# A change to a kernel

A Trainium2 kernel in Tile. Each change is traced through the code before it is run; then its result is given, and at the end why.

## The inputs

From the reference program:

~~~python
D_MODEL = 1024
BATCH = 1
SEQ = 1024
DEPTH = 1
GRID_W = 64
CTX_LEN = 256
HEAD_DIM = 64
NA_HEADS = 8
NA_WIDTH = NA_HEADS * HEAD_DIM
NA_WIN_H = 8
NA_WIN_W = 16
HY_WIDTH = D_MODEL // 2
HY_ORDER = 2
HY_SHORT = 3
HY_EMB = 33
HY_BANDS = (HY_EMB - 1) // 2
HY_FFN = 64
HY_FAST_DECAY = 0.3
HY_SLOW_DECAY = 1.5
HY_TARGET = 1e-2
HY_FILTER_SCALE = 0.008
HY_PROJ = (HY_ORDER + 1) * HY_WIDTH
FFN_HIDDEN = -(-(8 * D_MODEL) // (3 * 256)) * 256
N_MOD = 6
ROPE_THETA = 10000.0
RMS_EPS = 1e-6
NEG_INF = -1e30
IN_SPLITS = (NA_WIDTH, 2 * NA_WIDTH, 3 * NA_WIDTH, 3 * NA_WIDTH + HY_WIDTH,
             3 * NA_WIDTH + 2 * HY_WIDTH, 3 * NA_WIDTH + HY_PROJ, 3 * NA_WIDTH + HY_PROJ + D_MODEL)
IN_WIDTH = 3 * NA_WIDTH + HY_PROJ + 2 * D_MODEL
kernel_name = 'hybrid_na_hyena_dit_block'
_drawn_inputs = setup_inputs
def setup_inputs(seed: int = 0) -> dict:
    key = jax.random.key(seed)
    ks = jax.random.split(key, 32)
    f32 = jnp.float32
    def nrm(k, shape, scale):
        return jax.random.normal(k, shape, f32) * scale
    return {
        'x': nrm(ks[0], (BATCH, SEQ, D_MODEL), 1.0),
        'c': nrm(ks[1], (BATCH, D_MODEL), 1.0),
        'ctx': nrm(ks[2], (BATCH, CTX_LEN, D_MODEL), 1.0),
        'c_ctx': nrm(ks[3], (D_MODEL,), 1.0),
        'w_ada': nrm(ks[4], (DEPTH, D_MODEL, N_MOD * D_MODEL), D_MODEL ** -0.5),
        'b_ada': nrm(ks[5], (DEPTH, N_MOD * D_MODEL), 0.02),
        'norm1_g': 1.0 + nrm(ks[6], (DEPTH, D_MODEL), 0.02),
        'norm2_g': 1.0 + nrm(ks[7], (DEPTH, D_MODEL), 0.02),
        'w_in': nrm(ks[8], (DEPTH, D_MODEL, IN_WIDTH), D_MODEL ** -0.5),
        'na_rpb': nrm(ks[9], (DEPTH, NA_HEADS, 2 * NA_WIN_H - 1, 2 * NA_WIN_W - 1), 0.1),
        'hy_conv_w': nrm(ks[10], (DEPTH, HY_SHORT, HY_PROJ), HY_SHORT ** -0.5),
        'hy_conv_b': nrm(ks[11], (DEPTH, HY_PROJ), 0.02),
        'hy_ffn_w1': nrm(ks[12], (DEPTH, HY_EMB, HY_FFN), HY_EMB ** -0.5),
        'hy_ffn_b1': nrm(ks[13], (DEPTH, HY_FFN), 0.1),
        'hy_ffn_w2': nrm(ks[14], (DEPTH, HY_FFN, HY_FFN), HY_FFN ** -0.5),
        'hy_ffn_b2': nrm(ks[15], (DEPTH, HY_FFN), 0.1),
        'hy_sin_freq': 1.0 + nrm(ks[16], (DEPTH, HY_FFN), 0.05),
        'hy_ffn_w3': nrm(ks[17], (DEPTH, HY_FFN, 2 * HY_ORDER * HY_WIDTH), HY_FILTER_SCALE),
        'hy_bias': nrm(ks[18], (DEPTH, HY_ORDER, HY_WIDTH), 0.2),
        'w_na_o': nrm(ks[19], (DEPTH, NA_WIDTH, D_MODEL), NA_WIDTH ** -0.5),
        'w_hy_o': nrm(ks[20], (DEPTH, HY_WIDTH, D_MODEL), HY_WIDTH ** -0.5),
        'w_out': nrm(ks[21], (DEPTH, D_MODEL, D_MODEL), D_MODEL ** -0.5),
        'ffn_w1': nrm(ks[22], (DEPTH, D_MODEL, FFN_HIDDEN), D_MODEL ** -0.5),
        'ffn_w3': nrm(ks[23], (DEPTH, D_MODEL, FFN_HIDDEN), D_MODEL ** -0.5),
        'ffn_w2': nrm(ks[24], (DEPTH, FFN_HIDDEN, D_MODEL), FFN_HIDDEN ** -0.5),
        'final_g': 1.0 + nrm(ks[25], (D_MODEL,), 0.02),
    }
def setup_inputs(seed=0):
    import zlib
    import numpy as np
    out = dict(_drawn_inputs(seed))
    spreads = {}
    factors = {'norm1_g': 3.081, 'norm2_g': 6.051, 'na_rpb': 8.0, 'final_g': 2.835}
    for name, (base, spread) in spreads.items():
        noise = np.random.default_rng([zlib.crc32(name.encode()), seed]).standard_normal(out[name].shape)
        drawn = base * np.exp(spread * noise) if base else spread * noise
        out[name] = __import__('jax').numpy.asarray(drawn.astype(out[name].dtype))
    for name, factor in factors.items():
        out[name] = (out[name] * factor).astype(out[name].dtype)
    return out
~~~

## The kernel

This version passes the check below. Parts that the changes do not touch are left out, as marked.

~~~python
import math
from contextlib import ExitStack
import numpy as np
import concourse.bass as bass
import concourse.tile as tile
from concourse import mybir
from concourse.masks import make_identity
F32 = mybir.dt.float32
F32R = mybir.dt.float32r
AF = mybir.ActivationFunctionType
ALU = mybir.AluOpType
AX = mybir.AxisListType
PSUM = bass.MemoryType.PSUM
DRAM = bass.MemoryType.DRAM
P = 128
D = 1024
# ... lines 17 to 22 stand in the diff
S2 = math.sqrt(0.5)
RPB_FRONT = 144
RPB_LEN = 784
RPB_LOW = 95
RPB_WIN = 528
CBASE = (0, 8, 24, 32)
COFF = (15, 7, 7, -1)
TWO_PI = 2.0 * math.pi
C1 = 6.28125
C2 = TWO_PI - C1
MAGIC = 12582912.0
PI_LO = float(np.nextafter(np.float32(math.pi), np.float32(0)))
if PI_LO > math.pi:
    PI_LO = float(np.nextafter(np.float32(PI_LO), np.float32(0)))
def _constants():
    f32 = np.float32
# ... lines 39 to 41 left out
    fwd = np.zeros((4, P, 2, 3, P), f32)
    inv = np.zeros((4, P, 2, 3, P), f32)
    for ci, ks in enumerate(CLASSES):
        for j, kk in enumerate(ks):
# ... lines 46 to 49 left out
            fwd[ci, :, j, 0], fwd[ci, :, j, 1], fwd[ci, :, j, 2] = c, s, -s
            inv[ci, :, j, 0], inv[ci, :, j, 1], inv[ci, :, j, 2] = c.T, -s.T, s.T
    out["dft_f"], out["dft_i"] = fwd, inv
    L = T
# ... lines 54 to 59 left out
    out["feat"] = np.ascontiguousarray(np.concatenate([z.T, z[rev].T], 0))
    lo, hi = math.log(1e-2) / 1.5, math.log(1e-2) / 0.3
    deltas = np.abs(np.linspace(lo, hi, 512, dtype=f32))
    dec = np.exp((-t[:, None] * deltas[None, :]).astype(np.float64)).astype(f32) * f32(2.0 ** -10)
    drev = dec[rev].copy()
    drev[0] = 0.0
    both = np.stack([dec, drev], 1).reshape(4, 2, P, 2, 2, 256)
    out["decay"] = np.ascontiguousarray(both.transpose(4, 0, 3, 2, 1, 5)).reshape(2, 4, 2, P, 512)
    tok = np.arange(T)
    rows, cols = (tok // 64).astype(f32), (tok % 64).astype(f32)
    invf = (f32(10000.0) ** (-np.arange(16, dtype=f32) / f32(16))).astype(f32)
    cs, sn = np.zeros((P, T), f32), np.zeros((P, T), f32)
# ... lines 72 to 76 left out
    blk = lambda t: t.reshape(P, 2, 8, 4, 16).transpose(0, 1, 3, 2, 4).reshape(P, T)
# ... lines 78 to 83 left out
    for rb in range(2):
        for r in range(8):
            st = min(max(8 * rb + r - 4, 0), 8) - 4 * rb
            for k in range(12):
                if not st <= k < st + 8:
                    tab[r, 4 * rb:4 * rb + 4, k, :] = NEG
        for cb in range(4):
            for q in range(16):
                st = min(max(16 * cb + q - 8, 0), 48) - CBASE[cb]
                for k in range(32):
                    if not st <= k < st + 16:
# ... lines 95 to 98 left out
def _layout(i):
# ... lines 100 to 104 left out
    out["cc"] = C(np.stack([A("c")[0].reshape(8, P).T, A("c_ctx").reshape(8, P).T], -1))
# ... lines 106 to 108 left out
    out["ng"] = C(np.stack([A("norm1_g")[0].reshape(8, P).T, A("norm2_g")[0].reshape(8, P).T], 1))
# ... lines 110 to 124 left out
    for n, s in (("w_na_o", "wna"), ("w_hy_o", "why")):
        out[s] = C(A(n)[0].reshape(4, P, 8, P).transpose(2, 1, 0, 3)).reshape(8, P, 512)
    out["wout"] = C(A("w_out")[0].reshape(8, P, D))
    for n, s in (("ffn_w1", "w1"), ("ffn_w3", "w3")):
        out[s] = C(A(n)[0].reshape(8, P, NH, P).transpose(2, 1, 0, 3)).reshape(NH, P, D)
    out["w2"] = C(A("ffn_w2")[0].reshape(NH, P, D))
    out["fg"] = C(A("final_g")[None])
    return out
def _merged(*gens):
    live = [[g, n, 0] for g, n in gens]
    while live:
        live.sort(key=lambda e: (e[2] + 0.5) / e[1])
        e = live[0]
        try:
            n = next(e[0])
# ... lines 140 to 147 stand in the diff
class Block:
    def __init__(self, tc, a, out, dump=None):
        self.tc, self.nc, self.a, self.out = tc, tc.nc, a, out
        self.ready = {}
    def split(self, hi, lo, src):
        self.nc.scalar.copy(hi, src)
        self.nc.vector.tensor_sub(lo, src, hi.bitcast(F32))
    def weights(self, pool, src, n=D, tag="w"):
        nc = self.nc
        raw = pool.tile([P, D], F32, tag=tag + "r", name=tag + "r")[:, :n]
        nc.sync.dma_start(raw, src)
        hi = pool.tile([P, D], F32R, tag=tag + "h", name=tag + "h")[:, :n]
        lo = pool.tile([P, D], F32R, tag=tag + "l", name=tag + "l")[:, :n]
        self.split(hi, lo, raw)
        return hi, lo
    def gemm(self, ps, w, x, nk, width=512, pos=0):
        nc = self.nc
        (wh, wl), (xh, xl) = w, x
# ... lines 166 to 172 left out
    def setup(self, pool):
        nc, a = self.nc, self.a
        self.ident = pool.tile([P, P], F32, name="ident")
        make_identity(nc, self.ident)
# ... lines 177 to 193 left out
    def ada_early(self, pool, psf, ps):
        nc = self.nc
        b = pool.tile([P, 512], F32, tag="htmp", name="msb", bufs=3)
        nc.scalar.copy(b[:, 0:256], ps[:, 0:256])
        nc.vector.tensor_copy(b[:, 256:512], ps[:, 256:512])
        pt = psf.tile([P, 512], F32, tag="f", name="ada_t")
        for j in range(4):
            nc.tensor.transpose(pt[:, j * P:(j + 1) * P], b[:, j * P:(j + 1) * P], self.ident)
        v = pt.rearrange("p (k s j w) -> p s w j k", k=4, s=2, j=2)
        cols = lambda t: t.rearrange("p (j k) -> p j k", j=2)
        for w in range(2):
            sh, sc = cols(self.mod1[:, w, 1, :]), cols(self.mod1[:, w, 0, :])
            nc.vector.tensor_tensor(sh, v[:, 0, w], cols(self.bcol[:, 0, :]), op=ALU.add)
            nc.vector.tensor_tensor(sc, v[:, 1, w], cols(self.bcol[:, 1, :]), op=ALU.add)
            nc.vector.scalar_tensor_tensor(sc, sc, 1.0, cols(self.ng[:, 0, :]), op0=ALU.add, op1=ALU.mult)
# ... lines 209 to 215 left out
    def modulated(self, pool, psf, xs, n, mod, hi, lo):
        nc = self.nc
        for k in range(8):
            pt = psf.tile([P, 512], F32, tag="f", name="hT_ps")
            for j in range(n):
                nc.tensor.transpose(pt[:, j * P:(j + 1) * P], xs[j][:, k * P:(k + 1) * P], self.ident)
# ... lines 222 to 229 left out
    def hidden(self, pool, wpool, mp, hid, w3, hT, hcT, psf):
# ... lines 231 to 233 left out
        ps = psf.tile([P, 512], F32, tag="f", name="ada_ps")
        def load(j):
            x = pool.tile([P, D], F32, tag="x", name="x", bufs=10)
            nc.sync.dma_start(x, a["x"][j * P:(j + 1) * P, :] if j < 8 else a["ctx"][(j - 8) * P:(j - 7) * P, :])
            xs.append(x)
# ... lines 239 to 245 left out
        for k in range(8):
# ... lines 247 to 251 left out
            if k == 0:
                self.filter_hidden(mp, hid, psf)
            if 1 <= k < 5:
                load(k - 1)
            if k == 5:
                self.ready[4] = self.weights(wpool, a["w_in"][4])
        normed(0, 4, "rstd1")
        self.ada_early(pool, psf, ps)
        self.ready[5] = self.weights(wpool, a["w_in"][5])
        for j in range(4, 10):
            load(j)
        nc.gpsimd.dma_start(w3, a["fw3"])
        self.modulated(pool, psf, xs[0:4], 4, self.mod1[:, 0], hT[0][:, :, 0:512], hT[1][:, :, 0:512])
        normed(4, 6, "rstd1b")
        self.modulated(pool, psf, xs[4:8], 4, self.mod1[:, 0], hT[0][:, :, 512:T], hT[1][:, :, 512:T])
        self.modulated(pool, psf, xs[8:], 2, self.mod1[:, 1], hcT[0], hcT[1])
    def filter_hidden(self, pool, hid, psf):
# ... lines 269 to 271 left out
        z = pool.tile([66, T], F32, name="feat")
# ... lines 273 to 280 left out
        h1 = pool.tile([P, T], F32, name="fh1")
        for w, src, b, dst in ((w1, z, 0, h1), (w2, h1, 1, hid)):
            arg = pool.tile([P, T], F32, tag="farg", name="farg", bufs=1)
            kf = pool.tile([P, T], F32, tag="fkf", name="fkf", bufs=1)
            for h in range(2):
                sl = slice(h * 512, (h + 1) * 512)
                ps = psf.tile([P, 512], F32, tag="f", name="mlp_ps")
                nc.tensor.matmul(ps, w, src[:, sl], start=True, stop=True)
                nc.vector.tensor_scalar(arg[:, sl], ps, col[:, b:b + 1], col[:, 2:3], op0=ALU.add, op1=ALU.mult)
            nc.vector.tensor_scalar(kf, arg, 1.0 / TWO_PI, MAGIC, op0=ALU.mult, op1=ALU.add)
            nc.vector.tensor_scalar(kf, kf, MAGIC, None, op0=ALU.subtract)
            nc.vector.scalar_tensor_tensor(arg, kf, -C1, arg, op0=ALU.mult, op1=ALU.add)
            nc.vector.scalar_tensor_tensor(arg, kf, -C2, arg, op0=ALU.mult, op1=ALU.add)
            nc.vector.tensor_scalar(arg, arg, PI_LO, -PI_LO, op0=ALU.min, op1=ALU.max)
            nc.scalar.activation(dst, arg, AF.Sin)
    def filters(self, pool, psf, hid, w3):
        nc, a = self.nc, self.a
        for hf in range(2):
# ... lines 299 to 317 stand in the diff
                                               op0=ALU.mult, op1=ALU.add)
                x = pool.tile([P, 4, 2, 256], F32, tag="v8", name="fx")
                nc.vector.tensor_add(x[:, :, 0, :], v[1][:, :, 0, :], v[1][:, :, 1, :])
# ... lines 321 to 334 stand in the diff
        def level2(kappa, w):
            be = math.pi * (2 * kappa + 1) / 8
            t, g = math.tan(be), math.cos(be)
            x = pool.tile([P, 2, 2, 256], F32, tag="t4", name="x2")
            nc.vector.scalar_tensor_tensor(x[:, :, 0, :], w[:, 2:4, 1, :], t, w[:, 2:4, 0, :], op0=ALU.mult, op1=ALU.add)
            nc.vector.scalar_tensor_tensor(x[:, :, 1, :], w[:, 2:4, 0, :], -t, w[:, 2:4, 1, :], op0=ALU.mult, op1=ALU.add)
            fl = lambda u: u.rearrange("p a b c -> p (a b c)")
            for k, sg in ((kappa, g), (kappa + 4, -g)):
# ... lines 343 to 352 stand in the diff
            x = pool.tile([P, 2, 256], F32, tag="t2", name="x3", bufs=2)
            nc.vector.scalar_tensor_tensor(x[:, 0], b[:, 1, 1], t, b[:, 1, 0], op0=ALU.mult, op1=ALU.add)
# ... lines 355 to 366 stand in the diff
        nc.tensor.matmul(ps, m[:, 0], v.rearrange("p a b -> p (a b)"), start=True, stop=False)
# ... lines 368 to 374 stand in the diff
        nc.sync.dma_start(u, self.zd[o][hf])
        wp = pool.tile([P, 4, 2, 256], F32, tag="v8", name="wp")
        wm = pool.tile([P, 4, 2, 256], F32, tag="v8", name="wm")
        nc.vector.scalar_tensor_tensor(wp[:, :, 0, :], u[:, 4:8], S2, u[:, 0:4], op0=ALU.mult, op1=ALU.add)
        nc.scalar.mul(wp[:, :, 1, :], u[:, 4:8], -S2)
        nc.vector.scalar_tensor_tensor(wm[:, :, 0, :], u[:, 4:8], -S2, u[:, 0:4], op0=ALU.mult, op1=ALU.add)
        nc.scalar.mul(wm[:, :, 1, :], u[:, 4:8], S2)
        es = {}
        wk = {}
# ... lines 384 to 390 stand in the diff
                uv = us[j].rearrange("p (a b) -> p a b", a=2)
                t1 = pool.tile([P, 2, 256], F32, tag="t1", name="t1", bufs=1)
                t2 = pool.tile([P, 2, 256], F32, tag="t1b", name="t2", bufs=1)
                nc.vector.tensor_tensor(t1, uv, ks[:, 0:1, :].broadcast_to((P, 2, 256)), op=ALU.mult)
                nc.vector.tensor_tensor(t2, uv, ks[:, 1:2, :].broadcast_to((P, 2, 256)), op=ALU.mult)
# ... lines 396 to 402 stand in the diff
        def combine(ci, pb, bp):
            k = CLASSES[ci][0]
            e = pool.tile([P, 2, 2, 256], F32, tag="b", name="e", bufs=4)
            al = math.pi * (2 * k + 1) / 16
            t = math.tan(al)
            nc.vector.tensor_add(e[:, 0].rearrange("p a b -> p (a b)"), pb, bp)
            d = pool.tile([P, 2, 256], F32, tag="t2", name="d3", bufs=2)
            nc.vector.tensor_sub(d.rearrange("p a b -> p (a b)"), pb, bp)
            nc.vector.scalar_tensor_tensor(e[:, 1, 0], d[:, 1], -t, d[:, 0], op0=ALU.mult, op1=ALU.add)
            nc.vector.scalar_tensor_tensor(e[:, 1, 1], d[:, 0], t, d[:, 1], op0=ALU.mult, op1=ALU.add)
            es[k] = (e, math.cos(al))
            if ci % 2:
                kap = k - 4
                (ea, ca), (eb, cb) = es.pop(kap), es.pop(k)
                w = pool.tile([P, 4, 2, 256], F32, tag="v8", name="wk")
                d = pool.tile([P, 2, 2, 256], F32, tag="t4", name="d2")
                nc.vector.tensor_scalar_mul(ea[:, 1], ea[:, 1], ca)
                nc.vector.tensor_add(w[:, 0], ea[:, 0], eb[:, 0])
                nc.vector.tensor_sub(d[:, 0], ea[:, 0], eb[:, 0])
                nc.vector.scalar_tensor_tensor(w[:, 1], eb[:, 1], cb, ea[:, 1], op0=ALU.mult, op1=ALU.add)
                nc.vector.scalar_tensor_tensor(d[:, 1], eb[:, 1], -cb, ea[:, 1], op0=ALU.mult, op1=ALU.add)
                be = math.pi * (2 * kap + 1) / 8
                t = math.tan(be)
# ... lines 426 to 441 stand in the diff
        y = pool.tile([P, 8, 256], F32, tag="v8", name="yo")
        nc.vector.tensor_scalar_mul(w0[:, 2:4], w0[:, 2:4], c0)
        nc.vector.tensor_add(y[:, 0:2], w0[:, 0:2, 0, :], w2[:, 0:2, 0, :])
        nc.vector.scalar_tensor_tensor(y[:, 2:4], w2[:, 2:4, 0, :], c2, w0[:, 2:4, 0, :], op0=ALU.mult, op1=ALU.add)
        nc.vector.tensor_sub(fl(w0[:, 0:2]), fl(w0[:, 0:2]), fl(w2[:, 0:2]))
        nc.vector.scalar_tensor_tensor(fl(w0[:, 2:4]), fl(w2[:, 2:4]), -c2, fl(w0[:, 2:4]), op0=ALU.mult, op1=ALU.add)
        nc.vector.tensor_sub(y[:, 4:8], w0[:, :, 0, :], w0[:, :, 1, :])
        nc.vector.tensor_tensor(y[:, 0:4], y[:, 0:4], hx[:, 0:4], op=ALU.mult)
# ... lines 450 to 476 stand in the diff
            w = self.ready.pop(f)
            if i + 1 < len(chunks) and chunks[i + 1] not in self.ready:
                with self.tc.high_priority():
                    self.ready[chunks[i + 1]] = self.weights(wpool, self.a["w_in"][chunks[i + 1]])
            st = self.stg.tile([P, T], F32, tag="o", name="proj")
            ps = []
            for h in range(2):
                sl = slice(h * 512, (h + 1) * 512)
                ps.append(psg.tile([P, 512], F32, tag="g", name="in_ps"))
                self.gemm(ps[h], w, hT, 8, 512, h * 512)
                if f < 4:
                    nc.scalar.mul(st[:, sl].rearrange("p (c r i) -> p c r i", c=4, r=8),
                                  ps[h].rearrange("p (r c i) -> p c r i", r=8, c=4), 0.125)
                elif f < 12:
                    nc.scalar.copy(st[:, sl], ps[h])
                elif f < 24:
                    j = f - 12
                    c0, c1, c2, cb = (self.cw[:, j, n:n + 1] for n in range(4))
                    nc.scalar.activation(st[:, sl], ps[h], AF.Identity, bias=cb, scale=c1)
                    def tap(d0, d1, src, c):
                        nc.vector.scalar_tensor_tensor(st[:, d0:d1], src, c, st[:, d0:d1], op0=ALU.mult, op1=ALU.add)
                    if h == 0:
                        tap(1, 512, ps[0][:, 0:511], c0)
                        tap(0, 511, ps[0][:, 1:512], c2)
                    else:
                        tap(512, 513, ps[0][:, 511:512], c0)
                        tap(513, T, ps[1][:, 0:511], c0)
                        tap(511, T - 1, ps[1], c2)
# ... lines 505 to 514 stand in the diff
            elif f < 12:
                turn.append((st, 8, self.vd.rearrange("(n p) c -> p n c", p=P)[:, :, (f - 8) * P:(f - 7) * P]))
            elif f < 24:
                g, cc = j // 4, j % 4
                turn.append((st, 8, (self.zd[0] if g == 0 else self.hxd[g - 1])[cc // 2][:, :, (cc % 2) * P:(cc % 2 + 1) * P]))
            else:
                nc.gpsimd.dma_start(self.gd[f - 24], st)
            if 4 <= f < 12:
                sc = self.stg.tile([P, TC], F32, tag="oc", name="projc", bufs=1)
                nc.scalar.copy(sc, pc[:, 0:TC])
                if f < 8:
                    nc.gpsimd.dma_start(self.kcd[f - 4], sc)
                else:
                    turn.append((sc, 2, self.vcd.rearrange("(n p) c -> p n c", p=P)[:, :, (f - 8) * P:(f - 7) * P]))
            yield
    def attention(self, pool, kpool, prep, pss, pst, psy):
        nc, a = self.nc, self.a
        rope = [kpool.tile([P, T], F32, name=f"rope{j}") for j in range(4)]
        for j in range(4):
            nc.sync.dma_start(rope[j], a["rope"][j])
        hot = kpool.tile([P, P], F32R, name="hot")
        nc.gpsimd.dma_start(hot, a["hot"])
        mask = kpool.tile([P, 2, 384], F32R, name="mask")
        nc.gpsimd.dma_start(mask, a["mask"])
        vg = self.vd.rearrange("(r c) f -> r c f", c=64)
        nbias = 3
        bias = [kpool.tile([P, 640], F32, name=f"bias{i}") for i in range(nbias)]
        for b in bias:
            nc.vector.memset(b[:, 0:256], 0.0)
        swap = [i ^ 16 for i in range(32)]
        tiles = {}
        def prepare(pr):
# ... lines 547 to 555 left out
            tl["kr"] = [prep.tile([P, T], F32R, tag=n, name=n, bufs=2) for n in ("krh", "krl")]
            x = prep.tile([P, 512], F32, tag="raw", name="kcraw", bufs=3)
            nc.sync.dma_start(x[:, 0:TC], self.kcd[pr])
            tl["kc"] = [prep.tile([P, TC], F32R, tag=n, name=n, bufs=2) for n in ("kch", "kcl")]
            self.split(*tl["kc"], x[:, 0:TC])
            for h in range(2):
                sl = slice(512 * h, 512 * h + 512)
                for nm, src in (("k", self.qkd[4 + pr]), ("q", self.qkd[pr])):
                    x = prep.tile([P, 512], F32, tag="raw", name=nm + "raw", bufs=3)
                    nc.sync.dma_start(x, src[:, sl])
                    s = prep.tile([P, 512], F32, tag="shuf", name="shuf", bufs=2)
                    nc.vector.stream_shuffle(s, x, swap)
                    if nm == "q":
                        q = [prep.tile([P, 512], F32R, tag=n, name=n, bufs=3) for n in ("qh", "ql")]
                        self.split(*q, x)
                        tl["q"].append(q)
# ... lines 572 to 575 left out
                    if nm == "q":
                        q = [prep.tile([P, 512], F32R, tag=n, name=n, bufs=3) for n in ("qrh", "qrl")]
                        self.split(*q, x)
                        tl["qr"].append(q)
# ... lines 580 to 583 left out
        def scores(it, pr, rb, cb, hh):
# ... lines 585 to 593 left out
            kc = [t[b:b + 64] for t in tl["kc"]]
            ps = pss.tile([P, T], F32, tag="s", name="s_ps")
# ... lines 596 to 599 left out
            for i, (qq, kk) in enumerate(((1, 0), (0, 1), (0, 0))):
                nc.tensor.matmul(nb, qs[qq], kw[kk], start=False, stop=(i == 2))
            for i, (qq, kk) in enumerate(((1, 0), (0, 1), (0, 0))):
                nc.tensor.matmul(cx, qc[qq], kc[kk], start=(i == 0), stop=(i == 2))
# ... lines 604 to 611 left out
        def turn(pe):
            pt = pst.tile([P, T], F32, tag="t", name="pt_ps")
            for c in range(5):
                nc.tensor.transpose(pt[:, c * P:(c + 1) * P], pe[:, c * P:(c + 1) * P], self.ident)
            pts = pool.tile([P, 640], F32, tag="pts", name="pts", bufs=4)
            nc.scalar.copy(pts, pt[:, 0:640])
            return pts
        yrow = {}
        def values(pts, pr, rb, cb):
# ... lines 621 to 628 left out
            if rb == 0 and cb == 0:
                yrow[0] = pool.tile([P, T], F32, tag="yrow", name="yrow", bufs=2)
            dst = yrow[0].rearrange("p (r c) -> p r c", c=64)[:, 8 * rb:8 * rb + 8, 16 * cb:16 * cb + 16]
            nc.scalar.copy(dst, yp[:, 0:P].rearrange("p (r c) -> p r c", c=16))
# ... lines 633 to 636 left out
        yield
        one, two = {}, {}
        for it in range(len(items) + 4):
# ... lines 640 to 644 left out
            if 0 <= j < len(items):
                two[j] = turn(one.pop(j))
            j = it - 3
            if 0 <= j < len(items) and j % 2:
                values((two.pop(j - 1), two.pop(j)), *items[j][:3])
            if it % 2:
                yield
    def hyena_out(self, pool, wo, ps1):
        nc, a = self.nc, self.a
        yh = [pool.tile([P, 4, T], F32R, name=n, bufs=1) for n in ("yhh", "yhl")]
        for c in range(4):
            for h in range(2):
                sl = slice(h * 512, (h + 1) * 512)
                raw = pool.tile([P, 512], F32, tag="g", name="yhraw")
                nc.sync.dma_start(raw, self.yhd[c][:, sl])
                self.split(yh[0][:, c, sl], yh[1][:, c, sl], raw)
        yield
        for f in range(8):
            w = self.weights(wo, a["why"][f], 512, "wf")
            for h in range(2):
                sl = slice(h * 512, (h + 1) * 512)
                ps = ps1.tile([P, 512], F32, tag="f", name="hy_ps")
                self.gemm(ps, w, yh, 4, 512, h * 512)
                g = pool.tile([P, 512], F32, tag="g", name="ghy")
                nc.sync.dma_start(g, self.gd[8 + f][:, sl])
                nc.vector.tensor_tensor(g, ps, g, op=ALU.mult)
                nc.gpsimd.dma_start(self.hyd[f][:, sl], g)
                yield
    def ada_sums(self, pool):
        nc, a = self.nc, self.a
        for part in range(2, 6):
            acc = pool.tile([P, D], F32, tag="aacc", name="aacc", bufs=1)
            nc.vector.memset(acc, 0.0)
            nc.sync.dma_start(acc[0:1, :], a["b_ada"][0:1, part * D:(part + 1) * D])
            for k in range(8):
# ... lines 680 to 686 stand in the diff
        for h in range(2):
            sl = slice(h * 512, (h + 1) * 512)
            acc = pool.tile([P, 512], F32, tag="acc", name="acc")
            nc.sync.dma_start(acc, self.accd[part][:, sl])
            ps = psf.tile([P, 512], F32, tag="f", name="al_ps")
            if gate is not None:
                nc.tensor.matmul(ps, self.ones, acc, start=True, stop=True)
                nc.scalar.copy(gate[:, sl], ps)
                continue
            for k in range(4):
                nc.tensor.matmul(ps[:, 2 * k:2 * k + 2], acc[:, k * P:(k + 1) * P], self.ones[:, 0:2],
                                 start=True, stop=True)
            src = ps[:, 0:8].rearrange("p (k t) -> p k t", t=2)[:, :, 0]
            ks = slice(4 * h, 4 * h + 4)
            if part == 3:
                nc.vector.tensor_copy(self.mod2[:, 1, ks], src)
            else:
                nc.vector.scalar_tensor_tensor(self.mod2[:, 0, ks], src, 1.0, self.ng[:, 1, ks],
                                               op0=ALU.add, op1=ALU.mult)
        yield
    def run(self):
        tc, nc, a = self.tc, self.nc, self.a
        with ExitStack() as top:
            E = top.enter_context
            cpool = E(tc.tile_pool(name="const", bufs=1))
            dr = E(tc.tile_pool(name="scratch", bufs=1, space=DRAM))
            dt = lambda n, s: dr.tile(list(s), F32, name=n)
            self.spec = [[[[dt(f"spec{o}{h}{c}{j}", (P, 512)) for j in range(2)] for c in range(4)]
                          for h in range(2)] for o in range(2)]
            self.zd = [[dt(f"z{o}{h}", (P, 8, 256)) for h in range(2)] for o in range(2)]
            self.hxd = [[dt(f"hx{o}{h}", (P, 8, 256)) for h in range(2)] for o in range(2)]
            self.yhd = [dt(f"yh{c}", (P, T)) for c in range(4)]
            self.qkd = [dt(f"qk{c}", (P, T)) for c in range(8)]
            self.kcd = [dt(f"kc{c}", (P, TC)) for c in range(4)]
            self.vd = dt("vtok", (T, 512))
            self.vcd = dt("vctok", (TC, 512))
            self.yad = [dt(f"ya{c}", (P, T)) for c in range(4)]
            self.hyd = [dt(f"hyo{c}", (P, T)) for c in range(8)]
            self.accd = {j: dt(f"acc{j}", (P, D)) for j in range(2, 6)}
            self.gd = [dt(f"gate{c}", (P, T)) for c in range(16)]
            self.setup(cpool)
            with ExitStack() as s1:
                E1 = s1.enter_context
                hpool = E1(tc.tile_pool(name="hT", bufs=1))
# ... lines 731 to 737 stand in the diff
                w3 = fpool0.tile([P, D], F32, name="fw3")
                hcT = [fpool0.tile([P, 8, TC], F32R, name=n) for n in ("hcTh", "hcTl")]
                with tc.tile_pool(name="mlp", bufs=1, side="right") as mp:
                    with tc.tile_pool(name="x0", bufs=1, side="right") as xp:
                        self.hidden(xp, wpool, mp, hid, w3, hT, hcT, psf)
                self.stg = E1(tc.tile_pool(name="stg", bufs=2))
# ... lines 744 to 758 stand in the diff
                g1 = gp.tile([P, D], F32, name="g1")
                g2 = gp.tile([P, D], F32, name="g2")
                wf = E3(tc.tile_pool(name="wf", bufs=2))
                with ExitStack() as s4:
                    E4 = s4.enter_context
                    pss = E4(tc.tile_pool(name="pss", bufs=2, space=PSUM))
                    pst = E4(tc.tile_pool(name="pst", bufs=1, space=PSUM))
                    psy = E4(tc.tile_pool(name="psy", bufs=1, space=PSUM))
                    ps1 = E4(tc.tile_pool(name="ps1", bufs=1, space=PSUM))
                    kp = E4(tc.tile_pool(name="attk", bufs=1, side="right"))
                    pp = E4(tc.tile_pool(name="prep", bufs=2, side="right"))
                    ap = E4(tc.tile_pool(name="att", bufs=2))
                    hp = E4(tc.tile_pool(name="hyo", bufs=2))
                    lp = E4(tc.tile_pool(name="adal2", bufs=1))
                    def late():
                        for part, g in ((2, g1), (3, None), (4, None), (5, g2)):
                            yield from self.ada_late(lp, ps1, part, g)
                    _merge((self.attention(ap, kp, pp, pss, pst, psy), 35), (self.hyena_out(hp, wf, ps1), 17), (late(), 4))
                psf = E3(tc.tile_pool(name="psf3", bufs=8, space=PSUM))
                xpool = E3(tc.tile_pool(name="x1", bufs=1))
                x1 = [xpool.tile([P, D], F32, name=f"x1_{j}") for j in range(8)]
                with tc.tile_pool(name="w4b", bufs=3, side="right") as mp:
                    with tc.tile_pool(name="w4", bufs=2, side="right") as wp:
                        last = self.mix(wp, wf, mp, psf, g1, x1)
                    hp = E3(tc.tile_pool(name="h2", bufs=1))
                    h2 = [[hp.tile([P, 8, 512], F32R, name=f"h2{h}{n}") for n in "hl"] for h in range(2)]
                    with tc.tile_pool(name="n5", bufs=2) as np_:
                        for half in range(2):
# ... lines 787 to 789 left out
                            if half == 0:
                                self.ready["w1"] = self.weights(wf, a["w1"][0], D, "wf")
                                self.ready["w3"] = self.weights(wf, a["w3"][0], D, "wf")
                self.ffn(s3, wf, psf, g2, x1, h2)
    def mix(self, wp, wo, mp, psf, g1, x1):
        nc, a = self.nc, self.a
        ya = [wp.tile([P, 4, T], F32R, name=n, bufs=1) for n in ("yah", "yal")]
        for c in range(4):
            raw = wp.tile([P, T], F32, tag="yaraw", name="yaraw", bufs=4)
# ... lines 799 to 802 left out
        for f in range(8):
            wn = self.weights(wo, a["wna"][f], 512, "wf")
            raw = wp.tile([P, D], F32, tag="wor4", name="wor", bufs=2)
# ... lines 806 to 809 left out
            m = [mp.tile([P, T], F32R, tag=t, name=t) for t in ("mh", "ml")]
            for h in range(2):
# ... lines 812 to 814 left out
                ga = wp.tile([P, 2, 512], F32, tag="gate", name="gate")
# ... lines 816 to 820 left out
            gs.append((m, w))
# ... lines 822 to 843 left out
    def second_norm(self, np_, psf, x1, half, h2):
# ... lines 845 to 847 left out
        for jj in range(4):
            t = np_.tile([P, D], F32, tag="xn", name="xn", bufs=4)
            nc.scalar.activation(t, x1[4 * half + jj], AF.Square, accum_out=ssq[:, jj:jj + 1])
            xn.append(t)
# ... lines 852 to 855 left out
    def ffn(self, s3, wf, psf, g2, x1, h2):
        tc, nc, a = self.tc, self.nc, self.a
        wp = s3.enter_context(tc.tile_pool(name="w6", bufs=2))
        fg = wp.tile([P, D], F32, name="fg", bufs=1)
# ... lines 860 to 862 left out
        for c in range(NH):
            wa = self.ready.pop("w1", None) or self.weights(wf, a["w1"][c], D, "wf")
            wb = self.ready.pop("w3", None) or self.weights(wf, a["w3"][c], D, "wf")
            raw = wp.tile([P, D], F32, tag="w2r", name="w2r", bufs=1)
            nc.sync.dma_start(raw, a["w2"][c])
            nc.vector.tensor_tensor(raw, raw, g2, op=ALU.mult)
            w2 = [wp.tile([P, D], F32R, tag=t, name=t, bufs=G) for t in ("w2h", "w2l")]
            self.split(w2[0], w2[1], raw)
            g = [wp.tile([P, T], F32R, tag=t, name=t, bufs=G + 1) for t in ("gh", "gl")]
            for h in range(2):
# ... lines 873 to 875 left out
                pb = psf.tile([P, 512], F32, tag="f", name="b_ps")
                self.gemm(pb, wb, h2[h], 8)
                t = wp.tile([P, 512], F32, tag="silu", name="silu")
                nc.scalar.activation(t, pa, AF.Silu)
                nc.vector.tensor_tensor(t, pb, t, op=ALU.mult)
                self.split(g[0][:, sl], g[1][:, sl], t)
            gs.append((g, w2))
            if len(gs) < G:
                continue
            for j in range(8):
                self.rows(psf, x1[j], gs, j, "w2_ps")
                if c == NH - 1:
                    ssq = wp.tile([P, 1], F32, tag="ssq3", name="ssq3")
                    junk = wp.tile([P, D], F32, tag="w2r", name="junk3", bufs=1)
                    nc.scalar.activation(junk, x1[j], AF.Square, accum_out=ssq)
                    r = self.rstd(wp, ssq, 1, "rstd3")
# ... lines 892 to 896 left out
        self.pool, self.bufs = pool, bufs
    def tile(self, shape, dtype, tag, name, bufs=None):
        return self.pool.tile(shape, dtype, tag=tag, name=name, bufs=bufs or self.bufs.get(tag))
def program(nc, shapes):
    args = {n: nc.dram_tensor(f"in_{n}", s, F32, kind="ExternalInput").ap() for n, s in shapes.items()}
    out = nc.dram_tensor("out_y", (T, D), F32, kind="ExternalOutput").ap()
    with tile.TileContext(nc) as tc:
        Block(tc, args, out).run()
def kernel(**inputs):
    import concourse.bacc as bacc
    from concourse.bass_utils import run_bass_kernel_spmd
# ... lines 908 to 911 left out
    return np.asarray(r.results[0]["out_y"]).reshape(1, T, D)
~~~

## The check

Each version is built for the chip and then run in the instruction-level simulator with its race detector on. The run must end, and the outputs must be finite and agree with the reference within bounds. A version can fail by a data race, a semaphore race, a deadlock, NaN or inf, wrong values, a read of memory that it has not written, or a refusal by the build. The simulator fills memory that was never written with NaN and refuses most reads of bytes that still belong to an earlier tile. Tile gives a tile its slot at its first write; tiles of one tag take their slots in the order in which the code first writes them, while other ready work may be reordered; a deadlock over slots is found when the kernel is built.

## Change 1, to the kernel above

~~~diff
--- before.py
+++ after.py
@@ -17,6 +17,7 @@
 T = 1024
 TC = 256
 NH = 22
+SIDE = 340
 EPS = 1e-6
 NEG = -1e30
 CLASSES = ((0, 7), (4, 3), (2, 5), (6, 1))
@@ -140,8 +141,9 @@
         except StopIteration:
             live.remove(e)
             continue
-        e[2] += 1 if n is None else n
-        yield
+        n = 1 if n is None else n
+        e[2] += n
+        yield n
 def _merge(*gens):
     for _ in _merged(*gens):
         pass
@@ -299,19 +301,19 @@
             for o in range(2):
                 v = [pool.tile([P, 4, 2, 256], F32, tag="v8", name="fv") for _ in range(2)]
                 c0 = o * 512 + hf * 256
-                for n2 in range(8):
-                    if n2 % 2 == 0:
-                        for j in range(2):
-                            dec = pool.tile([P, 512], F32, tag="dec", name="dec", bufs=2)
-                            nc.sync.dma_start(dec, a["decay"][hf, n2 // 2, j])
-                            ps = psf.tile([P, 512], F32, tag="f", name="filt_ps")
-                            for n in range(2):
-                                nc.tensor.matmul(ps[:, n * 256:(n + 1) * 256],
-                                                 hid[64 * j:64 * j + 64, (n2 + n) * P:(n2 + n + 1) * P],
-                                                 w3[64 * j:64 * j + 64, c0:c0 + 256], start=True, stop=True)
-                            i = n2 % 4
-                            nc.vector.tensor_tensor(v[n2 // 4][:, i:i + 2, j, :], ps.rearrange("p (n c) -> p n c", n=2),
-                                                    dec.rearrange("p (n c) -> p n c", n=2), op=ALU.mult)
+                for n2 in range(0, 8, 2):
+                    for j in range(2):
+                        dec = pool.tile([P, 512], F32, tag="dec", name="dec", bufs=2)
+                        nc.sync.dma_start(dec, a["decay"][hf, n2 // 2, j])
+                        ps = psf.tile([P, 512], F32, tag="f", name="filt_ps")
+                        for n in range(2):
+                            nc.tensor.matmul(ps[:, n * 256:(n + 1) * 256],
+                                             hid[64 * j:64 * j + 64, (n2 + n) * P:(n2 + n + 1) * P],
+                                             w3[64 * j:64 * j + 64, c0:c0 + 256], start=True, stop=True)
+                        i = n2 % 4
+                        nc.vector.tensor_tensor(v[n2 // 4][:, i:i + 2, j, :], ps.rearrange("p (n c) -> p n c", n=2),
+                                                dec.rearrange("p (n c) -> p n c", n=2), op=ALU.mult)
+                    yield 1.3
                 b = pool.tile([1, 256], F32, tag="hb", name="hb", bufs=1)
                 nc.sync.dma_start(b, a["hbias"][0:1, o, hf, :])
                 nc.vector.scalar_tensor_tensor(v[0][0:1, 0, 0, :], b, 2.0 ** -10, v[0][0:1, 0, 0, :],
@@ -321,14 +323,18 @@
                 nc.vector.tensor_sub(x[:, :, 1, :], v[1][:, :, 1, :], v[1][:, :, 0, :])
                 fl = lambda t: t.rearrange("p a b c -> p (a b c)")
                 nc.vector.scalar_tensor_tensor(fl(v[1]), fl(x), S2, fl(v[0]), op0=ALU.mult, op1=ALU.add)
+                yield 4.6
                 nc.vector.scalar_tensor_tensor(fl(x), fl(x), -S2, fl(v[0]), op0=ALU.mult, op1=ALU.add)
-                yield
-                for ci, us in self.forward(pool, psf, v[1], x):
-                    for j in range(2):
-                        k = pool.tile([P, 512], F32, tag="ks", name="ks", bufs=3)
-                        nc.scalar.copy(k, us[j])
-                        nc.sync.dma_start(self.spec[o][hf][ci][j], k)
-                    yield
+                parts, spectra = self.forward(pool, psf, v[1], x)
+                for ci in range(5):
+                    if ci:
+                        for j, us in enumerate(spectra()):
+                            k = pool.tile([P, 512], F32, tag="ks", name="ks", bufs=3)
+                            nc.scalar.copy(k, us)
+                            nc.sync.dma_start(self.spec[o][hf][ci - 1][j], k)
+                    if ci < 4:
+                        parts()
+                        yield 5.4 if ci % 2 == 0 else 1.9
     def forward(self, pool, psf, wp, wm):
         nc = self.nc
         bs = {}
@@ -343,10 +349,13 @@
                 b = pool.tile([P, 2, 2, 256], F32, tag="b", name="b", bufs=4)
                 nc.vector.scalar_tensor_tensor(fl(b), fl(x), sg, fl(w[:, 0:2]), op0=ALU.mult, op1=ALU.add)
                 bs[k] = b
-        level2(0, wp)
-        for ci, (k, kc) in enumerate(CLASSES):
-            if ci == 2:
-                level2(2, wm)
+        classes = list(range(4))
+        queue = []
+        def parts():
+            ci = classes.pop(0)
+            if ci % 2 == 0:
+                level2(ci, wm if ci else wp)
+            k = CLASSES[ci][0]
             b = bs[k]
             al = math.pi * (2 * k + 1) / 16
             t, g = math.tan(al), math.cos(al)
@@ -355,12 +364,14 @@
             nc.vector.scalar_tensor_tensor(x[:, 1], b[:, 1, 0], -t, b[:, 1, 1], op0=ALU.mult, op1=ALU.add)
             m = pool.tile([P, 2, 3, P], F32, tag="mat", name="matf")
             nc.sync.dma_start(m, self.a["dft_f"][ci])
-            us = []
             for j in range(2):
                 av = pool.tile([P, 2, 256], F32, tag="a", name="a")
                 nc.vector.scalar_tensor_tensor(av, x, -g if j else g, b[:, 0], op0=ALU.mult, op1=ALU.add)
-                us.append(self.dft(psf, m[:, j], av))
-            yield ci, us
+                queue.append((m[:, j], av))
+        def spectra():
+            for _ in range(2):
+                yield self.dft(psf, *queue.pop(0))
+        return parts, spectra
     def dft(self, psf, m, v):
         nc = self.nc
         ps = psf.tile([P, 512], F32, tag="f", name="dft_ps")
@@ -368,7 +379,7 @@
         nc.tensor.matmul(ps[:, 0:256], m[:, 1], v[:, 1], start=False, stop=False)
         nc.tensor.matmul(ps[:, 256:512], m[:, 2], v[:, 0], start=False, stop=True)
         return ps
-    def conv(self, pool, psf, o, hf):
+    def conv(self, pool, psf, psg, o, hf):
         nc = self.nc
         fl = lambda t: t.rearrange("p a b c -> p (a b c)")
         u = pool.tile([P, 8, 256], F32, tag="v8", name="u")
@@ -384,7 +395,7 @@
         def product(ci, us):
             m = pool.tile([P, 2, 3, P], F32, tag="mat", name="mati")
             nc.sync.dma_start(m, self.a["dft_i"][ci])
-            pb = []
+            ys = []
             for j in range(2):
                 ks = pool.tile([P, 2, 256], F32, tag="k", name="k")
                 nc.sync.dma_start(ks, self.spec[o][hf][ci][j])
@@ -396,7 +407,10 @@
                 y = pool.tile([P, 2, 256], F32, tag="y", name="y")
                 nc.vector.tensor_sub(y[:, 0], t1[:, 0], t2[:, 1])
                 nc.vector.tensor_add(y[:, 1], t1[:, 1], t2[:, 0])
-                pb.append(self.dft(psf, m[:, j], y))
+                ys.append((m[:, j], y))
+            return ys
+        def inverse(ys):
+            pb = [self.dft(psf, *y) for y in ys]
             bp = pool.tile([P, 512], F32, tag="bp", name="bp")
             nc.scalar.copy(bp, pb[1])
             return pb[0], bp
@@ -426,16 +440,24 @@
                 nc.vector.scalar_tensor_tensor(w[:, 2:4, 0, :], d[:, :, 1, :], -t, d[:, :, 0, :], op0=ALU.mult, op1=ALU.add)
                 nc.vector.scalar_tensor_tensor(w[:, 2:4, 1, :], d[:, :, 0, :], t, d[:, :, 1, :], op0=ALU.mult, op1=ALU.add)
                 wk[kap] = (w, math.cos(be))
-        us, pbs = {}, {}
-        fwd = self.forward(pool, psf, wp, wm)
-        for st in range(6):
+        us, ys, pbs = {}, {}, {}
+        parts, spectra = self.forward(pool, psf, wp, wm)
+        for st in range(7):
+            n = 0
+            if 1 <= st < 5:
+                us[st - 1] = list(spectra())
+            if 2 <= st < 6:
+                pbs[st - 2] = inverse(ys.pop(st - 2))
+            if st >= 3:
+                combine(st - 3, *pbs.pop(st - 3))
+                n += 2 if st % 2 else 7
             if st < 4:
-                ci, us[st] = next(fwd)
+                parts()
+                n += 1.9 if st % 2 else 5.4
             if 1 <= st < 5:
-                pbs[st - 1] = product(st - 1, us.pop(st - 1))
-            if st >= 2:
-                combine(st - 2, *pbs.pop(st - 2))
-            yield 2.8
+                ys[st - 1] = product(st - 1, us.pop(st - 1))
+                n += 4
+            yield n
         hx = pool.tile([P, 8, 256], F32, tag="v8", name="hx")
         nc.sync.dma_start(hx, self.hxd[o][hf])
         (w0, c0), (w2, c2) = wk[0], wk[2]
@@ -450,27 +472,29 @@
         nc.vector.scalar_tensor_tensor(y[:, 4:8], y[:, 4:8], S2, hx[:, 4:8], op0=ALU.mult, op1=ALU.mult)
         if o == 0:
             nc.gpsimd.dma_start(self.zd[1][hf], y)
-        else:
-            for c in range(2):
-                st = self.stg.tile([P, T], F32, tag="o", name="yhT")
-                for h in range(2):
-                    ps = psf.tile([P, 512], F32, tag="f", name="yh_ps")
-                    for n in range(4):
-                        nc.tensor.transpose(ps[:, n * P:(n + 1) * P], y[:, 4 * h + n, c * P:(c + 1) * P], self.ident)
-                    nc.scalar.copy(st[:, h * 512:(h + 1) * 512], ps)
-                nc.gpsimd.dma_start(self.yhd[2 * hf + c], st)
-        yield 2.8
-    def tokens(self, psf, src, n, dst):
+            yield 7
+            return
+        yield 7
+        for c in range(2):
+            st = self.stg.tile([P, T], F32, tag="o", name="yhT")
+            for h in range(2):
+                ps = psg.tile([P, 512], F32, tag="c", name="yh_ps", bufs=1)
+                for n in range(4):
+                    nc.tensor.transpose(ps[:, n * P:(n + 1) * P], y[:, 4 * h + n, c * P:(c + 1) * P], self.ident)
+                nc.scalar.copy(st[:, h * 512:(h + 1) * 512], ps)
+            nc.gpsimd.dma_start(self.yhd[2 * hf + c], st)
+        yield 0.1
+    def tokens(self, psg, src, n, dst):
         nc = self.nc
         for h in range((n + 3) // 4):
             m = min(4, n - 4 * h)
-            ps = psf.tile([P, 512], F32, tag="f", name="tm_ps")
+            ps = psg.tile([P, 512], F32, tag="c", name="tm_ps", bufs=1)
             for j in range(m):
                 nc.tensor.transpose(ps[:, j * P:(j + 1) * P], src[:, (4 * h + j) * P:(4 * h + j + 1) * P], self.ident)
             st = self.stg.tile([P, 4, P], F32, tag="tm", name="tm")
             nc.scalar.copy(st[:, :m].rearrange("p a b -> p (a b)"), ps[:, :m * P])
             nc.gpsimd.dma_start(dst[:, 4 * h:4 * h + m], st[:, :m])
-    def project(self, chunks, wpool, psg, psf, hT, hcT):
+    def project(self, chunks, wpool, psg, hT, hcT):
         nc = self.nc
         turn = []
         for i, f in enumerate(chunks):
@@ -505,10 +529,10 @@
                 else:
                     nc.scalar.activation(st[:, sl], ps[h], AF.Sigmoid)
             if 4 <= f < 12:
-                pc = psf.tile([P, 512], F32, tag="f", name="ctx_ps")
+                pc = psg.tile([P, 512], F32, tag="c", name="ctx_ps", bufs=1)
                 self.gemm(pc[:, 0:TC], w, hcT, 8, TC)
             for t in turn:
-                self.tokens(psf, *t)
+                self.tokens(psg, *t)
             turn = []
             if f < 8:
                 nc.gpsimd.dma_start(self.qkd[f], st)
@@ -680,7 +704,7 @@
                 w = pool.tile([P, D], F32, tag="wal", name="wal", bufs=1)
                 nc.sync.dma_start(w, a["w_ada"][k, :, part * D:(part + 1) * D])
                 nc.vector.scalar_tensor_tensor(acc, w, self.cs[:, k, 0:1], acc, op0=ALU.mult, op1=ALU.add)
-                yield
+                yield 1.2
             nc.gpsimd.dma_start(self.accd[part], acc)
     def ada_late(self, pool, psf, part, gate):
         nc = self.nc
@@ -731,7 +755,7 @@
                 hT = [hpool.tile([P, 8, T], F32R, name=n) for n in ("hTh", "hTl")]
                 wpool = E1(tc.tile_pool(name="w", bufs=2))
                 psg = E1(tc.tile_pool(name="psg", bufs=2, space=PSUM))
-                psf = E1(tc.tile_pool(name="psf", bufs=6, space=PSUM))
+                psf = E1(tc.tile_pool(name="psf", bufs=5, space=PSUM))
                 first = ExitStack()
                 fpool0 = first.enter_context(tc.tile_pool(name="filt0", bufs=1, side="right"))
                 hid = fpool0.tile([P, T], F32, name="hid")
@@ -744,15 +768,15 @@
                 def side():
                     with tc.tile_pool(name="filt", bufs=3, side="right") as fp:
                         fgen = self.filters(_Bufs(fp, t4=1, mat=2, a=2, b=4), psf, hid, w3)
-                        yield from _merged((fgen, 20), (self.ada_sums(fp), 32))
+                        yield from _merged((fgen, 97), (self.ada_sums(fp), 39))
                     first.close()
                     with tc.tile_pool(name="conv", bufs=4, side="right") as cp:
                         cp = _Bufs(cp, t4=2, bp=2)
                         for o in range(2):
                             for hf in range(2):
-                                yield from self.conv(cp, psf, o, hf)
+                                yield from self.conv(cp, psf, psg, o, hf)
                 order = list(range(4, 24)) + list(range(4)) + list(range(24, 40))
-                _merge((side(), 124), (self.project(order, wpool, psg, psf, hT, hcT), 40))
+                _merge((side(), SIDE), (self.project(order, wpool, psg, hT, hcT), 40))
             with ExitStack() as s3:
                 E3 = s3.enter_context
                 gp = E3(tc.tile_pool(name="gates", bufs=1))
~~~

### Trace

1. The hunks in order.
 - `SIDE = 340`: a Python constant.
 - `_merged` adds `n` to `e[2]` and yields it.
 - `filters`: the `n2` loop steps by 2, yields are weighted, and `forward` is driven as `parts`/`spectra`. Tags: dec, v8, f, hb, ks.
 - `forward`: a generator becomes two closures. Tags: t4, b, t2, mat, a.
 - `conv`: takes `psg`; `product` splits into `product` and `inverse`; seven stages. Tags, among others: f, bp, y, mat, b, v8.
 - End of `conv`: `yh_ps` moves to `psg` tag "c", `bufs=1`.
 - `tokens`: `tm_ps` moves to `psg` tag "c", `bufs=1`.
 - `project`: `pc` moves to `psg` tag "c", `bufs=1`.
 - `ada_sums`: weight 1.2.
 - `run`: `psf` goes from 6 to 5; merge weights and call arguments change.

2. PSUM space. Tag "g" of `psg` has 2 banks, tag "c" has 1, and `psf` has 5. That makes 8, the bank count the Trainium skill's PSUM page gives per partition. No space is lost.

3. `_merged`. `n = 1 if n is None else n` comes before the addition, so a bare `yield` in `project` still counts 1. The yielded number reaches the outer merge through `yield from _merged(...)`. The weights decide interleaving only.

4. `filters`, the loop by hand. For n2 = 0: i = 0, `v[0][:, 0:2]`; for n2 = 2: i = 2; for n2 = 4: `v[1][:, 0:2]`; for n2 = 6: `v[1][:, 2:4]`. Both j are written, so all of `v` is filled before `hb` and `x` read it. `dec[hf, n2 // 2, j]` is indexed as before.

5. `filters` with `forward`. Trip ci = 0 calls `parts()`: `level2(0, wp)` writes bs[0] and bs[4], and two "a" tiles are queued. At ci = 1 `spectra()` pops both and `spec[..][0]` is stored, then `parts()` queues class 1. At ci = 2 `level2(2, wm)` runs, with `wm` being `x`, written by the `-S2` line before `forward` is called. At ci = 4 only `spectra()` runs, storing index 3. Could "a" with 2 slots jam? Each pair is read before the next pair is written in code order, so two slots hold it. "mat" with 2 is likewise consumed one class at a time.

6. `conv`, stage by stage, on tag "f" with 5 banks.
 - st = 1: us0 takes 2; `product(0)` reads them.
 - st = 2: us1 takes 2, pb0 takes 2; pb0[1] goes to `bp`.
 - st = 3: us2 takes 2 and pb1 takes 2 while pb0[0] is still held for `combine(0)`. That is 2 + 2 + 1 = 5.
 - st = 4 repeats it with us3, pb2 and pb1[0].
 - st = 5: pb3 takes 2 with pb2[0] held.
 
 Does anything else use tag "f" here? `yh_ps`, `tm_ps` and `pc` have left it, and the filter generator has ended. Five banks suffice; `combine(0)` needs nothing from pb1.

7. Other `conv` tags. "bp" with 2: bp0 and bp1 are live at st = 3, and bp2 comes after `combine(0)`. "b" with 4: b0, b4, b2, b6, then e0 at st = 3 takes a slot whose reads ended in `parts` of st 0 or 1; b6 is still read at st = 3. "v8" with 4: at the end wk0, wk2, `hx` and `y`, since `u`, `wp` and `wm` were last read by st = 2. "y" and "mat" carry a pair or one tile per direction across a stage, within 4 slots. es pairs: ci = 1 pops 0 and 4, ci = 3 pops 2 and 6. Those slots close.

8. Tag "c", one bank, three users. Who holds it across another user's first write? `yh_ps` is copied by `nc.scalar.copy(st[...], ps)` right after its four transposes, so it frees itself. In `tokens`, `tm_ps` is copied to `tm` before the next allocation. `pc` differs. In `project` the order is: `pc = psg.tile(... tag="c" ... bufs=1)` and `self.gemm(pc[:, 0:TC], w, hcT, 8, TC)`; then `for t in turn: self.tokens(psg, *t)`; then, further down, `nc.scalar.copy(sc, pc[:, 0:TC])`. `tm_ps` therefore stands between the write of `pc` and its only read. Is reordering enough to save that?

9. Trips. The order starts at f = 4. For f = 4..7, `turn` is empty: their `st` goes out by `qkd`, their `sc` by `kcd`. So `pc` is written and copied with no `tokens` between, and the bank passes on. At f = 8 `turn` is still empty on entry; afterwards it gets `(st8, 8, vd...)` and, since f is not below 8, `(sc8, 2, vcd...)`.

10. f = 9. The gemm writes pc9 into the single "c" bank. `tokens(st8)` wants `tm_ps` in the same bank, after pc9 in first-write order, so its transposes wait for pc9's release. That release needs `nc.scalar.copy(sc, pc[:, 0:TC])` into sc9. Could the scheduler pull this copy ahead of the transposes? It needs a slot for sc9: `sc = self.stg.tile([P, TC], F32, tag="oc", name="projc", bufs=1)`. That one slot belongs to sc8. sc8 is released only after `tokens(sc8, 2, ...)` transposes it, and that transpose writes a `tm_ps` in tag "c".

11. The chain closed: `tm_ps` for sc8 waits for pc9's bank; pc9's bank waits for the copy into sc9; sc9 waits for sc8's slot; sc8's slot waits for the transpose into `tm_ps`. Every edge is a one-slot tag or a data use, so no ordering of ready work breaks it. With the former `psf` of 6, `tm_ps` took another bank and sc8 drained while pc9 stayed open. The chain forms for f = 9 on any interleaving with `side`, because nothing in `side` frees either slot.

12. Remaining places. `yh_ps` in `psg` is written by TensorE and read by ScalarE, both legal on PSUM. The "o" tag of `stg` has 2 slots: `yhT` is released by its own store before the next. `conv`'s call passes `psg` in its new position, and `project` and `tokens` match their callers. `SIDE` is a module name read in `run`.

13. Weighing. Data order, indices, the five-bank budget and the eight-bank total hold. One fault is certain on every schedule: the cycle between the single "c" bank and the single "oc" slot at chunk 9. It concerns slots, so it should appear while the kernel is being built, before any value is computed. The forecast is a deadlock.

Verdict before the run: it deadlocks (chance of passing: 3 in 100).

### Result

The version deadlocked.

~~~text
DeadlockException: Deadlock detected!
Tile tm_ps_1360 (needed by I-1361, InstMatmult from kernel.py::493) is waiting for a slot of tag 'c' of pool 'psg' (bufs=1); all of that tag's slots are held by ctx_ps_1335.
Tile wh_1573 (needed by I-1575, InstTensorCopy from kernel.py::155) is waiting for a slot of tag 'wh' (without tag= or offset=, a tile's tag is its name) of pool 'w' (bufs=2); all of that tag's slots are held by wh_1278, wh_1409.
Tile projc_1382 (needed by I-1383, InstTensorCopy from kernel.py::548) is waiting for a slot of tag 'oc' of pool 'stg' (bufs=1); all of that tag's slots are held by projc_1237.
Tile wr_1878 (needed by I-1879, InstDMACopy from kernel.py::160) is waiting for a slot of tag 'wr' (without tag= or offset=, a tile's tag is its name) of pool 'w' (bufs=2); all of that tag's slots are held by wr_1571, wr_1755.
Tile proj_1413 (needed by I-1439, InstTensorCopy from kernel.py::515) is waiting for a slot of tag 'o' of pool 'stg' (bufs=2); all of that tag's slots are held by proj_1159, proj_1282.
Tile in_ps_1578 (needed by I-1579, InstMatmult from kernel.py::172) is waiting for a slot of tag 'g' of pool 'psg' (bufs=2); all of that tag's slots are held by in_ps_1414, in_ps_1440.
If the tiles on a line above must be live at the same time, raise bufs= for their tag or give some of them another tag.
  line 934, in kernel: program(nc, {n: v.shape for n, v in arrays.items()})
  line 927, in program: with tile.TileContext(nc) as tc:
~~~

## Trying a fix

Steps 8 to 11 found it: `tm_ps_1360` waits for tag 'c', held by `ctx_ps_1335`, while `projc_1382` waits for tag 'oc', held by `projc_1237`. One cure is that the transposes of the pending `turn` precede the writing of `pc`; exchanging the two blocks keeps every pool size.

~~~diff
--- before.py
+++ after.py
@@ -529,10 +529,10 @@
                 else:
                     nc.scalar.activation(st[:, sl], ps[h], AF.Sigmoid)
+            for t in turn:
+                self.tokens(psg, *t)
+            turn = []
             if 4 <= f < 12:
                 pc = psg.tile([P, 512], F32, tag="c", name="ctx_ps", bufs=1)
                 self.gemm(pc[:, 0:TC], w, hcT, 8, TC)
-            for t in turn:
-                self.tokens(psg, *t)
-            turn = []
             if f < 8:
                 nc.gpsimd.dma_start(self.qkd[f], st)
~~~

Each `tm_ps` is now copied out before `pc` is first written, and `sc8` is transposed before `sc9` needs the 'oc' slot, so the cycle is gone. No space changes: PSUM stays at 2 + 1 + 5 banks. In `conv` the five 'f' banks fit at st = 3, and the new merge weights start `conv` after about 16 chunks, past the stores of `zd[0]` that it reads. The remaining risk is a hidden fault in the left-out lines with five banks. Chance of passing: 88 in 100.

The patched version passed the check.

The run confirms that the exchange clears the cycle; the patched version was not run on a chip. The patch cures the fault for the check and keeps the change's eight banks and merge weights. It gives up only the written order in which the context gemm precedes the pending transposes, which one "c" slot could not let proceed beside an open `pc`. A second "oc" slot would also break the cycle by the code.

## Why change 1 failed

The deciding rule is Tile's: tiles of one tag are first written in the order of the code, and a slot is free again only after the last use of its tile, here the last read. So a one-slot tag jams when the reader of the open tile cannot run until a later tile of that same tag has been written and read. Before the change, `ctx_ps` and `tm_ps` shared tag "f" of `psf` with 6 slots, so the transposes could proceed beside the open tile.

On a chip. The build stops while the instructions are being ordered, so no program exists and nothing reaches a chip.

The trace in hindsight. Steps 8 to 11 decided it, naming both one-slot tags, the chunk and the closing data use.

Recounted and held: eight banks as 2 + 1 + 5; five "f" banks at st = 3 as us2 2, pb1 2 and pb0[0]; the "b", "bp" and "v8" reuse.

Step 12 is false in "`yhT` is released by its own store before the next": "o" has 2 slots, so both `yhT` tiles can be live together, and `proj` tiles share that tag, which the step leaves out.

The patched version leaves the "f", "b" and "o" lines alone, so its pass settles those doubts for the check. The trace named no second fault, and none showed.

To carry over. When a tile is moved to a tag with fewer slots, list every other first write of that tag between the tile's write and its last read. Where these need more slots than the tag has, ask whether the op that reads the tile needs a slot or a value that only one of those later tiles can free or supply.
